# A change to a kernel

A Trainium2 kernel in Tile. Each change is traced through the code before it is run; then its result is given, and at the end why.

## The inputs

From the reference program:

~~~python
D_MODEL = 1024
BATCH = 1
SEQ = 512
DEPTH = 2
RW_HEADS = 8
RW_HEAD_DIM = 64
RW_WIDTH = RW_HEADS * RW_HEAD_DIM
RW_DECAY_RANK = 64
RW_ICLR_RANK = 64
RW_GATE_RANK = 128
RW_COLS = 3 * RW_WIDTH + RW_DECAY_RANK + RW_ICLR_RANK + RW_GATE_RANK
RW_GN_EPS = 64e-5
RET_HEADS = 4
RET_QK_DIM = 64
RET_V_DIM = 128
RET_QK_WIDTH = RET_HEADS * RET_QK_DIM
RET_V_WIDTH = RET_HEADS * RET_V_DIM
RET_COLS = 2 * RET_QK_WIDTH + 2 * RET_V_WIDTH
RET_CHUNK = 128
ROPE_BASE = 10000.0
SG_GROUPS = 4
SG_CHUNK = 128
SG_WIDTH = 512
SG_GROUP_DIM = SG_WIDTH // SG_GROUPS
SG_COLS = 2 * SG_WIDTH
N_BRANCH = 3
BRANCH_WIDTH = 512
GATE_COLS = N_BRANCH * D_MODEL
IN_COLS = RW_COLS + RET_COLS + SG_COLS + GATE_COLS
D_FF = 2816
CONV_WIDTH = 3
EPS = 1e-6
kernel_name = "hybrid_rwkv7_retention_sgu_gated_merge"
~~~

The reference program's inputs, by name, type and shape:

~~~text
x: float32 [1, 512, 1024]
norm1_g: float32 [2, 1024]
w_in: float32 [2, 1024, 7424]
rw_mu: float32 [2, 1792]
rw_w0: float32 [2, 512]
rw_w_up: float32 [2, 64, 512]
rw_a0: float32 [2, 512]
rw_a_up: float32 [2, 64, 512]
rw_g_up: float32 [2, 128, 512]
rw_k_k: float32 [2, 512]
rw_k_a: float32 [2, 512]
rw_r_k: float32 [2, 8, 64]
rw_lnx_g: float32 [2, 8, 64]
rw_lnx_b: float32 [2, 8, 64]
sg_ln_g: float32 [2, 512]
sg_ln_b: float32 [2, 512]
sg_w_s: float32 [2, 4, 128, 128]
sg_b: float32 [2, 4, 128]
w_branch: float32 [2, 3, 512, 1024]
w_out: float32 [2, 1024, 1024]
norm2_g: float32 [2, 1024]
ffn_w_up: float32 [2, 1024, 5632]
ffn_conv_w: float32 [2, 3, 5632]
ffn_conv_b: float32 [2, 5632]
ffn_w_down: float32 [2, 2816, 1024]
final_g: float32 [1024]
~~~

## The kernel

This version passes the check below. Parts that the changes do not touch are left out, as marked.

~~~python
import math
from contextlib import ExitStack, nullcontext, suppress
import numpy as np
import concourse.bass as bass
from concourse import mybir
F32 = mybir.dt.float32
F32R = mybir.dt.float32r
AF = mybir.ActivationFunctionType
ALU = mybir.AluOpType
AX = mybir.AxisListType
ADD, SUB, MUL, POW, MAX = ALU.add, ALU.subtract, ALU.mult, ALU.pow, ALU.max
L = 2
D = 1024
S = 512
NC = 4
NFF = 22
DFF = 2816
RWC, RETC, SGC = 1792, 1536, 1024
NU, NR, NFP = 31, 16, 39
FILL = (33, 3, 1)
NRAW = 3
AHEAD = {None: 2, "r": 3, "f": 3, "u": 5}
EXP_HALF = math.exp(-0.5)
PC = {}
# ... lines 25 to 29 left out
NPC = _o
CC = {}
# ... lines 32 to 35 left out
NCC = _o
class Emit:
    def __init__(self, ctx, tc, a, plan=None):
# ... lines 39 to 42 left out
        tp = lambda n, b, **k: ctx.enter_context(tc.tile_pool(name=n, bufs=b, **k))
# ... lines 44 to 51 left out
        self.cnt = 0
    def nm(self, s):
        self.cnt += 1
        return f"{s}_{self.cnt}"
    def u(self, shape=(128, 512), dt=F32, n="u"):
        return self.up.tile(list(shape), dt, name=self.nm(n), tag="u")
    def acc(self, shape=(128, 512)):
        return self.pa.tile(list(shape), F32, name=self.nm("acc"), tag="acc")
    def sm(self, shape=(128, 512)):
        return self.ps.tile(list(shape), F32, name=self.nm("sm"), tag="sm")
    def small(self, shape, n="s", bufs=None):
        kw = {} if bufs is None else {"bufs": bufs}
        return self.sp.tile(list(shape), F32, name=self.nm(n), tag=n, **kw)
    def rw(self, shape, n, bufs):
        return self.rwp.tile(list(shape), F32, name=self.nm(n), tag=n, bufs=bufs)
    def r(self, shape=(128, 512), dt=F32, n="r"):
        return self.rg.tile(list(shape), dt, name=self.nm(n), tag="r")
    def unit(self, name, l, i, c0, n=512):
        at = len(self.used)
# ... lines 71 to 84 left out
    def kept(self, i):
        if self.keep:
            self.tc.keep_in_program_order(i)
    def load(self, u):
        name, l, i, c0, n, _ = u
        raw = self.wp.tile([128, 512], F32, name=self.nm("wr"), tag="wr", bufs=NRAW)
        with self.tc.high_priority():
            self.kept(self.nc.sync.dma_start(raw[:, :n], self.a[name][l, i][:, c0:c0 + n]))
        self.raws.append(raw)
        self.nraw += 1
    def part(self, u):
        raw, n, pool = self.raws.pop(0), u[4], u[5]
        if pool is None:
            hi, lo = [self.wp.tile([128, 512], F32R, name=self.nm(t), tag=t, bufs=3) for t in ("wh", "wl")]
        else:
            hi, lo = [{"f": self.f, "r": self.r, "u": self.u}[pool](dt=F32R, n=t) for t in ("sh", "sl")]
        with self.tc.high_priority() if pool is None else nullcontext():
            self.kept(self.nc.scalar.copy(hi[:, :n], raw[:, :n]))
            self.kept(self.nc.vector.tensor_tensor(lo[:, :n], raw[:, :n], hi[:, :n], op=SUB))
        self.parts.append((hi, lo))
        self.npart += 1
    def split(self, src, al=None):
        al = al or self.u
        hi, lo = al(dt=F32R, n="hi"), al(dt=F32R, n="lo")
        self.nc.scalar.copy(hi, src)
        self.nc.vector.tensor_tensor(lo, src, hi, op=SUB)
        return hi, lo
    def mm3(self, ps, w, x, start, stop):
        (wh, wl), (xh, xl) = w, x
        def mm(*x, **y):
            i = self.nc.tensor.matmul(*x, **y)
            if self.pin:
                self.tc.keep_in_program_order(i)
        mm(ps, wh, xl, start=start, stop=False)
        mm(ps, wh, xh, start=False, stop=False)
        mm(ps, wl, xh, start=False, stop=stop)
    def matF(self, ps, w, xs):
        for _ in self.matFg(ps, w, xs):
            pass
    def matFg(self, ps, w, xs):
        K = len(xs)
        for k0 in range(0, K, 4):
            nk = min(4, K - k0)
            hi, lo = self.unit(*w[:3], w[3] + k0 * 128, nk * 128)
            for j in range(nk):
                k = k0 + j
                sl = slice(j * 128, j * 128 + 128)
                self.mm3(ps, (hi[:, sl], lo[:, sl]), xs[k], k == 0, k == K - 1)
            yield
    def colF(self, l, idx):
        ps = self.acc()
        self.matF(ps, ("wall", l, idx, 0), self.h)
        return ps
    def supK(self, l, idx):
        pss = [self.acc() for _ in range(NC)]
        for k in range(8):
            w = self.unit("wall", l, idx + k // 2, k % 2 * 512)
            xh, xl = self.h[k]
            for c in range(NC):
                cs = slice(c * 128, c * 128 + 128)
                self.mm3(pss[c], (xh[:, cs], xl[:, cs]), w, k == 0, k == 7)
            if k < 7:
                yield
        return pss
    def supT(self, l, idx):
        w = [self.unit("wall", l, idx + k // 2, k % 2 * 512) for k in range(8)]
        for c in range(NC):
            ps = self.acc()
            for k in range(8):
                (wh, wl), (xh, xl) = w[k], self.h[k]
                xh, xl = xh[:, c * 128:c * 128 + 128], xl[:, c * 128:c * 128 + 128]
                self.mm3(ps, (xh, xl), (wh, wl), k == 0, k == 7)
            yield c, ps
    def norm_z(self, st, xj, gname):
        g = self.p(gname, len(st["z"]))
        hi, lo = self.u(dt=F32R, n="hi"), self.u(dt=F32R, n="lo")
        self.kept(self.nc.scalar.activation(hi, xj, AF.Copy, scale=g))
        self.kept(self.nc.vector.scalar_tensor_tensor(lo, xj, g, hi, op0=MUL, op1=SUB))
        st["z"].append((hi, lo))
    def norm_sq(self, st, xj):
        sq = self.u(n="sq")
        self.kept(self.nc.scalar.activation(sq, xj, AF.Square))
        if st["acc"] is not None:
            self.kept(self.nc.vector.tensor_tensor(sq, st["acc"], sq, op=ADD))
        st["acc"] = sq
    def norm_new(self):
        return {"z": [], "acc": None}
    def norm_stats(self, st):
        nc = self.nc
        pt = self.sm((128, 4))
        for c in range(NC):
            self.tc.keep_in_program_order(nc.tensor.matmul(pt[:, c:c + 1], st["acc"][:, c * 128:c * 128 + 128], self.c("ones")[:, 0:1], start=True, stop=True))
        ms = self.small((128, 4), "ms")
        nc.vector.tensor_scalar(ms, pt, 1.0 / D, 1e-6, op0=MUL, op1=ADD)
        self.rsT = self.small((128, 4), "rs")
        nc.gpsimd.tensor_tensor(self.rsT, ms, self.c("mhalf")[:, 0:4], op=POW)
    def norm_rows(self):
        pb = self.sm()
        for c in range(NC):
            self.tc.keep_in_program_order(self.nc.tensor.transpose(pb[:, c * 128:c * 128 + 128], self.rsT[:, c:c + 1].to_broadcast([128, 128]), self.c("ident")))
        self.rsF = self.small((128, 512), "rsF", bufs=1)
        self.nc.scalar.copy(self.rsF, pb)
    def firstF(self, l, ids, st, at):
        self.h = st["z"]
        pss = [self.acc() for _ in ids]
        gs = [self.matFg(ps, ("wall", l, i, 0), self.h) for ps, i in zip(pss, ids)]
        self.pin = True
        for i, g in enumerate(gs + gs):
            if i == at[0]:
# ... lines 194 to 196 left out
            next(g)
        self.pin = False
        return pss
    def c(self, n):
        i = list(CC).index(n)
        end = list(CC.values())[i + 1] if i + 1 < len(CC) else NCC
        return self.con[:, CC[n]:end]
    def p(self, n, j):
        return self.pc[:, PC[n] + j:PC[n] + j + 1]
    def run(self):
        nc, tc, a, V = self.nc, self.tc, self.a, self.nc.vector
        self.con = self.cp.tile([128, NCC], F32, name="con")
        self.rst = self.cp.tile([128, 512], F32, name="rst")
        self.bonesR = self.cp.tile([128, 128], F32R, name="bonesR")
        self.ones = self.cp.tile([128, 128], F32, name="ones")
        V.memset(self.rst, 1.0)
        V.memset(self.ones, 1.0)
        nc.scalar.copy(self.small((128, 1), "ms"), self.rst[:, 0:1])
        wu = self.acc()
        for i in range(6):
            nc.tensor.matmul(wu[:, 0:256], self.rst[:, 0:128], self.rst[:, 256:512], start=True, stop=True)
        self.load_pc(0)
        st = self.norm_new()
        xs = [self.u(n="x") for _ in range(8)]
        self.keep = True
        with tc.high_priority():
            for j in range(8):
                tc.keep_in_program_order((nc.scalar if j in (1, 3) else nc.sync).dma_start(xs[j], a["xT"][:, j, :]))
                if self.plan and j in (0, 2, 3):
                    self.load(self.plan[self.nraw])
        for step in "z0 w z1 z2 w z3 w z4 z5 w z6 z7 w s0 s1 s2 w s3 s4 s5 s6 s7".split():
            if step == "w":
                if self.plan:
                    if self.nraw == self.npart:
                        self.load(self.plan[self.nraw])
                    self.part(self.plan[self.npart])
            elif step[0] == "z":
                self.norm_z(st, xs[int(step[1])], "n1")
            else:
                self.norm_sq(st, xs[int(step[1])])
        self.keep = False
        tc.keep_in_program_order(nc.scalar.dma_start(self.con, a["con"]))
        xd = [a["xT"][:, j, :] for j in range(8)]
        for l in range(L):
# ... lines 241 to 250 left out
    def load_pc(self, l):
        self.pc = self.sp.tile([128, NPC], F32, name=self.nm("pc"), tag="pc")
        self.tc.keep_in_program_order(self.nc.scalar.dma_start(self.pc, self.a["pcols"][l]))
    def mixer(self, l, nst):
        self.pool = None
        with self.tc.tile_pool(name=f"rw{l}", bufs=1) as rp:
            self.rwp = rp
            self.filler = self.fillers(l)
            st = self.rwkv(l, nst)
        for _ in self.filler:
            pass
        self.rp = self.tc.tile_pool(name=f"ff{l}", bufs=NFP)
# ... lines 263 to 277 left out
        for step in "S S 0 0 R U S 0 R 0 U S 0 0 R 0 0 R 2 2 Y 2 1 2 1 2 1 2 1 2 1 2 1 1 1".split():
            if step == "S":
                ysg.append(self.sgu_out(len(ysg)))
            elif step == "R":
                self.ret_chunk(next(chunk))
            elif step == "U":
                next(rest), next(rest)
            elif step == "Y":
                yret = self.ret_out()
            elif step == "0":
                mg.append(self.merge(l, 0, len(mg), yrw))
            elif step == "2":
                mg[m2] = self.merge(l, 2, m2, ysg, mg[m2])
                m2 += 1
# ... lines 292 to 294 left out
    def fillers(self, l):
        yield from self.gates(l)
        yield from self.ret_proj(l)
        self.ug = []
        yield from self.sgu_u(l, range(2))
    def gates(self, l):
        self.gd = {}
        for br in range(3):
            for m in range(8):
# ... lines 304 to 311 left out
                d = self.dp.tile([128, 512], F32, name=self.nm("gd"))
                self.nc.scalar.dma_start(d, t)
                self.gd[br, m] = d
                yield
    def fill(self, n, pin=False):
        self.pin = pin
        for _ in range(n):
            next(self.filler, None)
        self.pin = False
    def f(self, shape=(128, 512), dt=F32, n="a"):
        return self.fp.tile(list(shape), dt, name=self.nm(n), tag="a")
    def rwkv(self, l, nst):
        nc, V, A, a = self.nc, self.nc.vector, self.nc.scalar, self.a
        T, P = nc.tensor, nc.gpsimd
        q8 = lambda t: t.rearrange("p (c t) -> p c t", t=64)
        pcol = lambda n, w: self.pc[:, PC[n]:PC[n] + w]
        omu = self.small((128, 14), "omu", bufs=1)
        V.tensor_scalar(omu, pcol("mu", 14), -1.0, 1.0, op0=MUL, op1=ADD)
        haw = self.small((128, 8), "haw")
        V.tensor_scalar(haw, pcol("a0", 8), 0.5, None, op0=MUL)
        hka = self.small((128, 4), "hka")
        V.tensor_scalar(hka, pcol("ka", 4), 0.5, None, op0=MUL)
        oka = self.small((128, 4), "oka")
        V.tensor_scalar(oka, pcol("ka", 4), -0.5, 1.0, op0=MUL, op1=ADD)
        nkk = self.small((128, 4), "nkk")
        V.tensor_scalar(nkk, pcol("kk", 4), -0.5, None, op0=MUL)
        n2, nw = self.small((128, 32), "n2"), self.small((128, 4, 4, 2), "nw")
        wua = self.u(n="wua")
        self.tc.keep_in_program_order(nc.scalar.dma_start(wua, a["wua"][l]))
        Wh, Wl = self.split(wua)
        ids, at = ((12, 4, 0), (3, 4)) if l else ((12, 4, 0, 8), (6, 7))
        ready = dict(zip(ids, self.firstF(l, ids, nst, at)))
        def col(m):
            ps = ready.pop(m) if m in ready else self.colF(l, m)
            p = self.r(n="rwp")
            V.tensor_tensor(p, ps, self.rsF, op=MUL)
            t = self.r(n="rwc")
            A.activation(t, p, AF.Identity, scale=omu[:, m:m + 1])
            V.scalar_tensor_tensor(t[:, 1:], p[:, :511], self.p("mu", m), t[:, 1:], op0=MUL, op1=ADD)
            return t
        wa = col(12)
        A.activation(wa[0:64, :], wa[0:64, :], AF.Tanh)
        Xh, Xl = self.split(wa)
        GB = self.rwp.tile([128, 32, 128], F32, name=self.nm("GB"))
        F = self.rwp.tile([128, 4, 8], F32, name=self.nm("F"))
        ub = self.rwp.tile([128, 4, 2, 64], F32, name=self.nm("UB"))
        nc.gpsimd.memset(ub, 0.0)
        hv = [slice(0, 64), slice(64, 128)]
        AG, BK, Vf, bv = [], [], [], []
        kc, rc = [], []
        def cols3(m):
            kc.append(col(4 + m))
            rc.append(col(m))
            Vf.append(col(8 + m))
        def prep(m):
            k, r, v = kc[m], rc[m], Vf[m]
            ms = slice(m * 128, m * 128 + 128)
            pL, pA = self.sm(), self.sm()
            for i in range(3):
                w, x = (Wh, Wh, Wl)[i], (Xl, Xh, Xh)[i]
                for ks, o in ((slice(64, 128), pA), (slice(0, 64), pL)):
                    T.matmul(o, w[ks, ms], x[ks, :], start=i == 0, stop=i == 2)
            ag = self.rw((128, 2, 8, 128), "ag", 4)
            bk = self.rw((128, 8, 2, 64), "bk", 4)
            t1, t2, t3 = [self.rw((128, 2, 512), "cs", 3) for _ in range(3)]
            ld = t1[:, 0, :]
            cx = t1.rearrange("p a t -> p (a t)")[:, 504:1024].rearrange("p (c t) -> p c t", t=65)
            ci, tha = t2[:, 0, :], t2[:, 1, :]
            kkn = t3[:, 0, :]
            A.activation(kkn, k, AF.Square, scale=self.p("kk", m))
            pn = self.sm((128, 4, 2))
            for i in range(4):
                T.matmul(pn[:, i, :], kkn[:, i * 128:i * 128 + 128], self.c("bones2"), start=True, stop=True)
            V.tensor_scalar(nw[:, m], pn, 1e-24, None, op0=MAX)
            A.activation(ld, pL, AF.Tanh, scale=0.5, bias=haw[:, 4 + m:5 + m])
            V.tensor_scalar(ld, ld, -0.5 * EXP_HALF, -0.5 * EXP_HALF, op0=MUL, op1=ADD)
            V.tensor_tensor_scan(ci, self.rst, ld, 0.0, op0=MUL, op1=ADD)
            V.tensor_tensor(cx[:, :, 1:65], q8(ci), q8(ci)[:, :, 31:32].to_broadcast([128, 8, 64]), op=SUB)
            V.tensor_scalar(cx[:, :, 0:1], q8(ci)[:, :, 31:32], -1.0, None, op0=MUL)
            Eout = ci
            A.activation(q8(Eout), cx[:, :, 1:65], AF.Exp, scale=-1.0)
            A.activation(cx, cx, AF.Exp)
            Ein, Eex = cx[:, :, 1:65], cx[:, :, 0:64]
            f = F[:, m, 0:7]
            V.reciprocal(f, cx[:, 1:8, 0])
            V.tensor_tensor(f, f, cx[:, 0:7, 64], op=MUL)
            A.activation(tha, pA, AF.Tanh, scale=0.5, bias=haw[:, m:m + 1])
            for h in range(2):
                V.tensor_tensor(ag[hv[h], h, :, 64:128], q8(r)[hv[h]], Ein[hv[h]], op=MUL)
            for h in range(2):
                V.scalar_tensor_tensor(ag[hv[h], h, :, 0:64], q8(k)[hv[h]], self.p("kk", m)[hv[h]], Eex[hv[h]], op0=MUL, op1=MUL)
            V.scalar_tensor_tensor(kkn, tha, 1.0, k, op0=ADD, op1=MUL)
            A.activation(tha, tha, AF.Identity, scale=hka[:, m:m + 1], bias=oka[:, m:m + 1])
            for h in range(2):
                V.scalar_tensor_tensor(bk[hv[h], :, h, :], q8(kkn)[hv[h]], nkk[hv[h], m:m + 1], q8(Eout)[hv[h]], op0=MUL, op1=MUL)
            kp = k
            V.tensor_tensor(kp, k, tha, op=MUL)
            for h in range(2):
                V.tensor_tensor(bk[hv[h], :, 1 - h, :], q8(kp)[hv[h]], q8(Eout)[hv[h]], op=MUL)
            causal = lambda t: P.affine_select(t, t, [[0, 8], [1, 2], [1, 64]], ALU.is_ge, 0.0, base=-1, channel_multiplier=-1)
            for g in range(2):
                pgs = [self.sm((128, 4, 128)) for _ in range(2)]
                for j in range(4):
                    c = 4 * g + j
                    for h in range(2):
                        T.matmul(pgs[h][:, j, :], bk[hv[h], c, :, :].rearrange("p a t -> p (a t)"), ag[hv[h], h, c, :], start=True, stop=True)
                for h in range(2):
                    o = 1 - h
                    A.copy(GB[hv[h], 8 * m + 4 * g:8 * m + 4 * g + 4, :], pgs[h][hv[h]])
                    A.copy(ag[hv[o], h, 4 * g:4 * g + 4, :], pgs[h][hv[o]])
            for h in range(2):
                causal(GB[hv[h], 8 * m:8 * m + 8, :].rearrange("p c (a t) -> p c a t", a=2))
                causal(ag[hv[1 - h], h].rearrange("p c (a t) -> p c a t", a=2))
            d = bk[:, 0:7].rearrange("p c a t -> p c (a t)")
            P.tensor_tensor(d, d, f.unsqueeze(2).to_broadcast([128, 7, 128]), op=MUL)
            V.scalar_tensor_tensor(kp, r, self.p("rk", m), kp, op0=MUL, op1=MUL)
            kh, kl = self.split(kp, self.r)
            pbn = self.sm()
            T.matmul(pbn, self.bonesR, kl, start=True, stop=False)
            T.matmul(pbn, self.bonesR, kh, start=False, stop=True)
            V.tensor_tensor(kp, v, pbn, op=MUL)
            AG.append(ag); BK.append(bk); bv.append(kp)
        if l == 0:
            V.memset(self.rst[:, 0:512:64], 0.0)
            A.copy(self.bonesR, self.c("bones"))
        cols3(0)
        cols3(1)
        prep(0)
        cols3(2)
        prep(1)
        cols3(3)
        prep(2)
        gd = col(13)
        prep(3)
        A.activation(gd, gd, AF.Tanh, scale=0.5)
        V.tensor_scalar(gd, gd, 0.5, 0.5, op0=MUL, op1=ADD)
        for h in range(2):
            for i in range(2):
                V.reciprocal(n2[hv[h]].rearrange("p (m c i) -> p m c i", m=4, i=2)[:, :, :, i], nw[hv[i], :, :, h])
        self.solve(GB, n2)
        W, yT = [None] * 8, []
        fS = None
        po = self.tc.keep_in_program_order
        def vpair(c):
            pv = self.sm((128, 4, 128))
            for m in range(4):
                po(T.transpose(pv[:, m, :], Vf[m][:, c * 64:c * 64 + 128], self.c("ident")))
            wp = self.rw((128, 2, 4, 2, 64), "cs", 3)
            for i in range(2):
                W[c + i] = wp[:, i]
                for h in range(2):
                    A.copy(W[c + i][hv[1 - h], :, h, :], pv[hv[i], :, 64 * h:64 * h + 64])
        vpair(0)
        for h in range(2):
            P.memset(W[0][hv[h], :, h, :], 0.0)
        for c in range(8):
            if c % 2 == 0:
                y = self.r(n="y")
            elif c < 7:
                vpair(c + 1)
            w = W[c]
            if c < 7:
                pb = self.sm((128, 4, 128))
                for m in range(4):
                    po(T.transpose(pb[:, m, :], BK[m][:, c, :, :].rearrange("p a t -> p (a t)"), self.c("ident")))
                if c % 2 == 0:
                    bts = self.rw((128, 2, 4, 128), "cs", 3)
                bt = bts[:, c % 2]
                A.copy(bt, pb)
            self.fill(FILL[2], True)
            px, py = self.sm((128, 4, 64)), self.sm((128, 4, 64))
            for o, i in ((px, 0), (py, 64)):
                for m in range(4):
                    for h in range(2):
                        po(T.matmul(o[hv[h], m, :], AG[m][:, h, c, i:i + 64], w[:, m, h, :], start=m == 0, stop=i == 0, skip_group_check=True))
            A.copy(ub[hv[0], :, 0, :], px[hv[0]])
            V.tensor_copy(ub[hv[1], :, 1, :], px[hv[1]])
            self.fill(FILL[2], True)
            pu = self.sm((128, 2, 4, 64))
            for m in range(4):
                for h in range(2):
                    po(T.matmul(pu[hv[h], 0, m, :], GB[:, 8 * m + c, 0:64], ub[:, m, h, :], start=m == 0, stop=True, skip_group_check=True))
            A.copy(w[hv[0], :, 0, :], pu[hv[0], 0])
            V.tensor_copy(w[hv[1], :, 1, :], pu[hv[1], 0])
            for h in range(2):
                P.tensor_copy(ub[hv[h], :, h, :], w[hv[h], :, h, :])
            self.fill(FILL[2], True)
            if c < 7:
                for m in range(4):
                    for h in range(2):
                        po(T.matmul(pu[hv[h], 1, m, :], bt[:, m, hv[h]], w[:, m, h, :], start=False, stop=True, skip_group_check=True))
                wn = W[c + 1]
                for h in range(2):
                    d = wn[hv[h], :, h, :]
                    if c == 0:
                        V.tensor_copy(d, pu[hv[h], 1])
                    else:
                        V.tensor_tensor(d, pu[hv[h], 1], fS[hv[h]], op=ADD)
                if c < 6:
                    fS = self.rw((128, 4, 64), "fS", 2)
                    for h in range(2):
                        P.tensor_tensor(fS[hv[h]], wn[hv[h], :, h, :], F[hv[h], :, c + 1:c + 2].to_broadcast([64, 4, 64]), op=MUL)
            for m in range(4):
                for h in range(2):
                    po(T.matmul(py[hv[h], m, :], GB[:, 8 * m + c, 64:128], ub[:, m, h, :], start=False, stop=True, skip_group_check=True))
            yr = hv[c % 2]
            for h in range(2):
                A.copy(y[yr].rearrange("p (m h d) -> p m h d", h=2, d=64)[:, :, h, :], py[hv[h]])
            if c % 2 == 0:
                continue
            h8 = lambda t: t.rearrange("p (h d) -> p h d", d=64)
            s1 = self.small((128, 8), "s1")
            V.tensor_reduce(s1, h8(y), axis=AX.X, op=ADD)
            V.tensor_scalar(s1, s1, 1.0 / 64, None, op0=MUL)
            V.tensor_tensor(h8(y), h8(y), s1.unsqueeze(2).to_broadcast([128, 8, 64]), op=SUB)
            sq = self.r(n="ysq")
            A.activation(sq, y, AF.Square)
            s2 = self.small((128, 8), "s2")
            V.tensor_reduce(s2, h8(sq), axis=AX.X, op=ADD)
            V.tensor_scalar(s2, s2, 1.0 / 64, 64e-5, op0=MUL, op1=ADD)
            rs = self.small((128, 8), "rs8")
            nc.gpsimd.tensor_tensor(rs, s2, self.c("mhalf")[:, 0:8], op=POW)
            V.tensor_tensor(h8(y), h8(y), rs.unsqueeze(2).to_broadcast([128, 8, 64]), op=MUL)
            yT.append(y)
        return yT, bv, gd
    def rwkv_out(self, l, yT, bv, gd):
        nc, V, A, T, a = self.nc, self.nc.vector, self.nc.scalar, self.nc.tensor, self.a
        gw, gx = self.split(self.gup, self.f), self.split(gd, self.f)
        self.yrw = []
        for m in range(4):
            ms = slice(m * 128, m * 128 + 128)
            pt = self.sm()
            for c in range(NC):
                T.transpose(pt[:, c * 128:c * 128 + 128], yT[c][:, ms], self.c("ident"))
            t = self.f(n="yF")
            A.activation(t, pt, AF.Identity, scale=self.p("lg", m), bias=self.p("lb", m))
            V.tensor_tensor(t, t, bv[m], op=ADD)
            pg = self.sm()
            self.mm3(pg, (gw[0][:, ms], gw[1][:, ms]), gx, True, True)
            V.tensor_tensor(t, t, pg, op=MUL)
            self.yrw.append(self.split(t, self.f))
            yield
    def solve(self, G, n2):
        V, A, T = self.nc.vector, self.nc.scalar, self.nc.tensor
        flat = lambda t: t.rearrange("p t s -> p (t s)")
        grp = [slice(32 * i, 32 * i + 32) for i in range(4)]
        def diag(d):
            for i, R in enumerate(grp):
                g = G[R, :, 32 * (i % 2):32 * (i % 2) + 32]
                o, s = (d[R], g) if d is GD else (g, d[R])
                if i < 2:
                    A.copy(o, s)
                else:
                    self.nc.gpsimd.tensor_copy(o, s)
        GD = self.rw((128, 32, 32), "cs", 3)
        diag(GD)
        NS = self.rw((128, 32, 32), "cs", 3)
        TS = self.rw((128, 32, 32), "cs", 3)
        TMP = self.rwp.tile([128, 288], F32, name=self.nm("TMP"))
        V.memset(TS, 0.0)
        V.memset(flat(TS)[:, 0:1024:33], 1.0)
        V.transpose(NS, GD.rearrange("p u t -> p t u"))
        nu = TMP[:, 256:288]
        V.transpose(nu, n2)
        V.tensor_tensor(NS, NS, nu.unsqueeze(1).to_broadcast([128, 32, 32]), op=MUL)
        for k in range(31):
            r, c = 31 - k, k + 1
            tmp = TMP[:, :r * c].rearrange("p (r c) -> p r c", c=c)
            V.tensor_tensor(tmp, NS[:, k + 1:, k:k + 1].to_broadcast([128, r, c]),
                            TS[:, k:k + 1, :c].to_broadcast([128, r, c]), op=MUL)
            V.tensor_tensor(TS[:, k + 1:, :c], TS[:, k + 1:, :c], tmp, op=ADD)
        V.tensor_tensor(TS, TS, nu.unsqueeze(2).to_broadcast([128, 32, 32]), op=MUL)
        TD = self.rw((128, 32, 32), "cs", 3)
        V.transpose(TD.rearrange("p u s -> p s u"), TS.rearrange("p t s -> p s t"))
        TT = self.rw((128, 32, 32), "cs", 3)
        V.transpose(TT.rearrange("p u t -> p t u"), TS)
        diag(TT)
        lo = [slice(64 * h, 64 * h + 32) for h in range(2)]
        hi = [slice(64 * h + 32, 64 * h + 64) for h in range(2)]
        self.fill(FILL[0])
        for g in range(2):
            self.fill(FILL[1], g > 0)
            us = range(16 * g, 16 * g + 16)
            zs = self.r((128, 16, 32), n="zs")
            z = [self.sm((128, 16, 32)) for _ in range(2)]
            for i, u in enumerate(us):
                for h in range(2):
                    T.matmul(z[h][hi[h], i, :], G[lo[h], u, 32:64], TD[lo[h], u, :], start=True, stop=True)
            for h in range(2):
                A.copy(zs[hi[h]], z[h][hi[h]])
            self.fill(FILL[2], True)
            pt = [self.sm((128, 16, 32)) for _ in range(2)]
            for i, u in enumerate(us):
                for h in range(2):
                    T.matmul(pt[h][lo[h], i, :], zs[hi[h], i, :], TT[hi[h], u, :], start=True, stop=True)
            for h in range(2):
                A.copy(G[lo[h], 16 * g:16 * g + 16, 32:64], pt[h][lo[h]])
    def ret_proj(self, l):
        nc, V, A, a = self.nc, self.nc.vector, self.nc.scalar, self.a
        pss = yield from self.supK(l, 14)
        self.ro, self.vt, self.yg, self.R = [], [], [], None
        for c, ps in enumerate(pss):
            if c % 2 == 0:
                tab = [self.u((128, 2, 256), n="tab") for _ in range(2)]
                for i in range(2):
                    nc.scalar.dma_start(tab[i], a["rot"][:, i, c:c + 2, :])
            s = self.u(n="qs")
            A.activation(s, ps, AF.Identity, scale=self.rsT[:, c:c + 1])
            src = s.rearrange("p (h e d) -> p h e d", e=2, d=32)
            Cc, Ss = [t[:, c % 2, :].rearrange("p (h d) -> p h d", d=32) for t in tab]
            o = self.u(n="ro")
            ov = o.rearrange("p (h e d) -> p h e d", e=2, d=32)
            b = self.u((128, 8, 2, 32), n="rb_")
            V.tensor_tensor(ov, src, Cc.unsqueeze(2).to_broadcast([128, 8, 2, 32]), op=MUL)
            V.tensor_tensor(b[:, :, 0, :], src[:, :, 1, :], Ss, op=MUL)
            V.tensor_tensor(b[:, :, 1, :], src[:, :, 0, :], Ss, op=MUL)
            V.tensor_tensor(ov[:, :, 0, :], ov[:, :, 0, :], b[:, :, 0, :], op=SUB)
            V.tensor_tensor(ov[:, :, 1, :], ov[:, :, 1, :], b[:, :, 1, :], op=ADD)
            self.ro.append(o)
        yield
        pss = yield from self.supK(l, 18)
        for c, ps in enumerate(pss):
            t = self.u(n="vt")
            A.activation(t, ps, AF.Identity, scale=self.rsT[:, c:c + 1])
            self.vt.append(t)
        yield
        pss = yield from self.supK(l, 22)
        for c, ps in enumerate(pss):
            g, th = self.u(n="sgg"), self.u(n="sth")
            A.activation(g, ps, AF.Identity, scale=self.rsT[:, c:c + 1])
            A.activation(th, g, AF.Tanh, scale=0.5)
            V.scalar_tensor_tensor(g, th, 1.0, g, op0=ADD, op1=MUL)
            self.yg.append(g)
        yield
    def ret_heads(self):
        A, V, T = self.nc.scalar, self.nc.vector, self.nc.tensor
        self.qB, self.kF = [], []
        for j in range(2):
            row = [self.r((128, 2, 2, 128), n="qB") for _ in range(2)]
            for q in row:
                for h in range(2):
                    self.nc.gpsimd.memset(q[64 * h:64 * h + 64, :, 1 - h, :], 0.0)
            self.qB.append(row)
        for j in range(4):
            pt = self.sm((128, 4, 128))
            for c in range(NC):
                T.transpose(pt[:, c, :], self.ro[c][:, j * 128:j * 128 + 128], self.c("ident"))
            if j < 2:
                for i in range(2):
                    for h in range(2):
                        hs = slice(64 * h, 64 * h + 64)
                        (A.copy if h else V.tensor_copy)(self.qB[j][i][hs, :, h, :], pt[hs, 2 * i:2 * i + 2, :])
            else:
                t = self.r((128, 4, 128), n="kF")
                A.copy(t, pt)
                self.kF.append(t)
    def ret_chunk(self, c):
        nc, V, A, T = self.nc, self.nc.vector, self.nc.scalar, self.nc.tensor
# ... lines 670 to 672 left out
        for j in range(2):
            pS = self.sm((128, 2, 128))
            T.matmul(pS, self.kF[j][:, c, :], q[j], start=True, stop=True)
            sc = self.u((128, 2, 128), n="sc")
            V.tensor_tensor(sc, pS, self.c("rmask")[:, 256 * j:256 * j + 256].rearrange("p (h i) -> p h i", i=128), op=MUL)
            scs.append(sc)
        for j in range(2):
            pO = self.sm((128, 2, 128))
            if c > 0:
                for h in range(2):
                    T.matmul(pO[:, h, :], q[j][:, h, :], R[:, j, :], start=h == 0, stop=False, skip_group_check=True)
            for h in range(2):
                hs = slice((2 * j + h) * 128, (2 * j + h) * 128 + 128)
                T.matmul(pO[:, h, :], scs[j][:, h, :], v[:, hs], start=c == h == 0, stop=True, skip_group_check=True)
            y = self.u((128, 2, 128), n="ry")
            A.copy(y, pO)
            sq = self.u((128, 2, 128), n="rsq")
            A.activation(sq, y, AF.Square)
# ... lines 691 to 693 left out
            rr = self.small((128, 2), "rrr")
            nc.gpsimd.tensor_tensor(rr, ss, self.c("mhalf")[:, 0:2], op=POW)
            for h in range(2):
                o = g[:, (2 * j + h) * 128:(2 * j + h) * 128 + 128]
                V.scalar_tensor_tensor(o, y[:, h, :], rr[:, h:h + 1], o, op0=MUL, op1=MUL)
        if c < NC - 1:
            kd = self.r((128, 4, 64), n="kd")
            V.tensor_tensor(kd, self.ro[c][:, 256:512].rearrange("p (h d) -> p h d", d=64),
                            self.c("kdec").unsqueeze(2).to_broadcast([128, 4, 64]), op=MUL)
            pk = self.sm((128, 4, 128))
            for j in range(2):
                T.matmul(pk[:, 2 * j:2 * j + 2, :], kd[:, 2 * j:2 * j + 2, :].rearrange("p h d -> p (h d)"), v[:, j * 256:j * 256 + 256], start=j == 0, stop=True, skip_group_check=True)
            Rn = self.small((128, 2, 128), "R")
            for h in range(2):
# ... lines 708 to 714 left out
    def ret_out(self):
        out = []
        for h in range(4):
            pt = self.sm()
            for c in range(NC):
                self.nc.tensor.transpose(pt[:, c * 128:c * 128 + 128], self.yg[c][:, h * 128:h * 128 + 128], self.c("ident"))
            out.append(self.split(pt, self.f))
        return out
    def sgu_v(self, l):
        nc, V, A, a = self.nc, self.nc.vector, self.nc.scalar, self.a
        self.vg = []
        for c, ps in self.supT(l, 30):
# ... lines 727 to 734 left out
            rs = self.small((128, 1), "brs")
            nc.gpsimd.tensor_tensor(rs, ve, self.c("mhalf")[:, 0:1], op=POW)
            V.tensor_scalar(v, v, mv[:, 0:1], rs[:, 0:1], op0=SUB, op1=MUL)
            self.vg.append(v)
            yield
    def sgu_u(self, l, gs):
        for g in gs:
            pu = self.acc()
            f = self.matFg(pu, ("wall", l, 26 + g, 0), self.h)
            next(f)
            yield
            next(f)
            ug = self.u(n="sgu")
            self.nc.vector.tensor_tensor(ug, pu, self.rsF, op=MUL)
            self.nc.scalar.activation(ug, ug, AF.Gelu)
            self.ug.append(ug)
            yield
    def sgu_bias(self):
        nc, V = self.nc, self.nc.vector
        bs, ws = self.bs, self.ws
        pb = self.sm((128, 4, 128))
        nc.tensor.matmul(pb, self.ones, ws, start=True, stop=True)
        for g in range(4):
            V.scalar_tensor_tensor(bs[:, g, :], pb[:, g, :], self.p("sb", g), bs[:, g, :], op0=MUL, op1=ADD)
    def sgu_out(self, g):
        V, T = self.nc.vector, self.nc.tensor
        pm = self.sm((128, 4, 128))
        for c in range(NC):
            T.matmul(pm[:, c, :], self.vg[c][:, g * 128:g * 128 + 128], self.ws[:, g, :], start=True, stop=True)
        t = self.u((128, 4, 128), n="sgm")
        V.scalar_tensor_tensor(t, pm, self.p("sg", g), self.bs[:, g, :].unsqueeze(1).to_broadcast([128, 4, 128]), op0=MUL, op1=ADD)
        t2 = t.rearrange("p c i -> p (c i)")
        V.tensor_tensor(t2, t2, self.ug[g], op=MUL)
        return self.split(t2, self.f)
    def merge(self, l, br, m, y, sum=None, add=None):
        nc = self.nc
        t = self.f(n="gth")
        nc.gpsimd.dma_start(t, self.gd[br, m])
        ps = self.acc()
        self.matF(ps, ("wall", l, 58 + br * 4 + m // 2, m % 2 * 512), y)
        nc.vector.scalar_tensor_tensor(t, t, 1.0, ps, op0=ADD, op1=MUL)
        if sum is None:
            return t
        (add or nc.gpsimd).tensor_tensor(sum, sum, t, op=ADD)
        return sum
    def wout(self, l, mg, xd, st):
        nc, V = self.nc, self.nc.vector
# ... lines 782 to 792 left out
    def ffn_up(self, l, st):
        nc, V, A = self.nc, self.nc.vector, self.nc.scalar
        nt = [0]
        def at():
            nt[0] += 1
            return (self.f if nt[0] <= NFP else self.r)(dt=F32R, n="ah")
        act = []
        first = self.firstF(l, (78, 79, 80), st, (3, 4))
        for i in range(NFF):
# ... lines 802 to 815 left out
            V.tensor_tensor(th, th, v, op=MUL)
            hi, lo = at(), at()
            A.copy(hi, th)
            V.tensor_tensor(lo, th, hi, op=SUB)
            act.append((hi, lo))
        return act
    def ffn_down(self, l, act, x, st):
        nc, V = self.nc, self.nc.vector
# ... lines 824 to 826 left out
        for m in range(8):
            if l == L - 1 and m == 7:
                break
            ps = self.acc()
# ... lines 831 to 835 left out
            if l < L - 1:
                d = self.dp.tile([128, 512], F32, name=self.nm("xd"))
                nc.gpsimd.dma_start(d, x[m])
                xd.append(d)
        return x, xd
    def finish(self, l, act, x, acc):
        nc, V, A, T = self.nc, self.nc.vector, self.nc.scalar, self.nc.tensor
        self.pool = "u"
        w = [self.unit("wdn", l, 7, k * 512, min(512, DFF - k * 512)) for k in range(6)]
        po = self.tc.keep_in_program_order
        pt = self.sm((128, 4))
        hs = [slice(0, 256), slice(256, 512)]
        pss = [self.acc((128, 256)) for _ in range(2)]
        def prod(h, k0, k1):
            for k in range(k0, k1):
                ks = slice(k % 4 * 128, k % 4 * 128 + 128)
                (wh, wl), (xh, xl) = w[k // 4], act[k]
                self.mm3(pss[h], (wh[:, ks], wl[:, ks]), (xh[:, hs[h]], xl[:, hs[h]]), k == 0, k == NFF - 1)
        def square(h):
            xi = x[7][:, hs[h]]
            po(V.scalar_tensor_tensor(xi, pss[h], 0.5, xi, op0=MUL, op1=ADD))
            sq = self.u((128, 256), n="sq")
            A.activation(sq, xi, AF.Square)
            return sq
        def stats(h, sq):
            for e in range(2):
                c = 2 * h + e
                po(T.matmul(pt[:, c:c + 1], sq[:, 128 * e:128 * e + 128], self.c("ones"), start=False, stop=True, skip_group_check=True))
            ms, rs = self.small((128, 2), "ms"), self.small((128, 2), "rs")
            po(V.tensor_scalar(ms, pt[:, 2 * h:2 * h + 2], 1.0 / D, 1e-6, op0=MUL, op1=ADD))
            nc.gpsimd.tensor_tensor(rs, ms, self.c("mhalf")[:, 0:2], op=POW)
            return rs
        def out(h, rs):
            pb = self.sm((128, 256))
            for e in range(2):
                po(T.transpose(pb[:, 128 * e:128 * e + 128], rs[:, e:e + 1].to_broadcast([128, 128]), self.c("ident")))
            return pb
        def scale(h, pb, js):
            for j in js:
                t = self.u((128, 256), n="o")
                po(V.scalar_tensor_tensor(t, x[j][:, hs[h]], self.p("fg", j), pb, op0=MUL, op1=MUL))
                (nc.sync if j % 2 else nc.scalar).dma_start(self.a["out"][:, j, hs[h]], t)
        self.pin = True
        prod(0, 0, 8)
        for c in range(NC):
            po(T.matmul(pt[:, c:c + 1], acc[:, 128 * c:128 * c + 128], self.c("ones"), start=c == 0, stop=False, skip_group_check=True))
        prod(0, 8, NFF)
        sq = square(0)
# ... lines 884 to 891 left out
_INV_FREQ = [float.fromhex(s) for s in (
# ... lines 893 to 923 left out
def _chunks(w):
    K, N = w.shape
    return w.reshape(K // 128, 128, N // 128, 128).transpose(2, 1, 0, 3).reshape(N // 128, 128, K)
def _tblock(w):
    return w.reshape(4, 2, 128, 512).transpose(0, 2, 1, 3).reshape(4, 128, 1024)
def _cols(v):
    return v.reshape(-1, 128).T
# ... lines 931 to 964 left out
def kernel(**inputs):
# ... lines 966 to 970 left out
    for last in (False, True):
        nc = _bacc.Bacc("TRN2", target_bir_lowering=False, num_devices=1)
        args = {n: nc.dram_tensor(n, v.shape, F32, kind="ExternalInput").ap() for n, v in arrays.items()}
        args["out"] = nc.dram_tensor("out", (128, 8, S), F32, kind="ExternalOutput").ap()
# ... lines 975 to 984 left out
~~~

## The check

Each version is built for the chip and then run in the instruction-level simulator with its race detector on. The run must end, and the outputs must be finite and agree with the reference within bounds. A version can fail by a data race, a semaphore race, a deadlock, NaN or inf, wrong values, a read of memory that it has not written, or a refusal by the build. The simulator fills memory that was never written with NaN and refuses most reads of bytes that still belong to an earlier tile. Tile gives a tile its slot at its first write; tiles of one tag take their slots in the order in which the code first writes them, while other ready work may be reordered; a deadlock over slots is found when the kernel is built. The race detector takes semaphore waits and drains, with what follows from them, as order. Queue order serves between TensorE's matmuls and transposes, except in the row-tile case below; on another engine it does not order a compute instruction's write after an earlier compute instruction's read, whatever the distance. It also counts as data races, when nothing orders them, two engines on one PSUM bank and 32-partition quadrant, reads included; two matmuls from different row tiles of one tiling mode into one bank and quadrant; and two Pool instructions in which different Q7 cores both read or both write the same 16 partitions, the cores being counted from each operand's start partition. A wait on an engine's compute instruction covers its earlier compute instructions. Most reads of SBUF or PSUM bytes last written under another tensor's name are refused, padding included.

## Change 1, to the kernel above

~~~diff
--- before.py
+++ after.py
@@ -354,8 +354,7 @@
         Xh, Xl = self.split(wa)
         GB = self.rwp.tile([128, 32, 128], F32, name=self.nm("GB"))
         F = self.rwp.tile([128, 4, 8], F32, name=self.nm("F"))
-        ub = self.rwp.tile([128, 4, 2, 64], F32, name=self.nm("UB"))
-        nc.gpsimd.memset(ub, 0.0)
+        xb = self.rwp.tile([128, 4, 64], F32, name=self.nm("XB"))
         hv = [slice(0, 64), slice(64, 128)]
         AG, BK, Vf, bv = [], [], [], []
         kc, rc = [], []
@@ -467,7 +466,8 @@
         for c in range(8):
             if c % 2 == 0:
                 y = self.r(n="y")
-            elif c < 7:
+            self.fill(FILL[2], True)
+            if c % 2 and c < 7:
                 vpair(c + 1)
             w = W[c]
             if c < 7:
@@ -478,45 +478,48 @@
                     bts = self.rw((128, 2, 4, 128), "cs", 3)
                 bt = bts[:, c % 2]
                 A.copy(bt, pb)
+            pxy = self.sm((128, 2, 4, 64))
+            px, py = pxy[:, 0], pxy[:, 1]
+            for m in range(4):
+                for h in range(2):
+                    po(T.matmul(py[hv[1 - h], m, :], AG[m][:, h, c, 64:128], w[:, m, h, :], start=m == 0, stop=False, skip_group_check=True))
+            for m in range(4):
+                for h in range(2):
+                    po(T.matmul(px[hv[h], m, :], AG[m][:, h, c, 0:64], w[:, m, h, :], start=False, stop=True, skip_group_check=True))
+            A.copy(xb[hv[0]], px[hv[0]])
+            V.tensor_copy(xb[hv[1]], px[hv[1]])
             self.fill(FILL[2], True)
-            px, py = self.sm((128, 4, 64)), self.sm((128, 4, 64))
-            for o, i in ((px, 0), (py, 64)):
-                for m in range(4):
+            pu, pn = self.sm((128, 4, 64)), self.sm((128, 4, 64))
+            for m in range(4):
+                if c < 7:
                     for h in range(2):
-                        po(T.matmul(o[hv[h], m, :], AG[m][:, h, c, i:i + 64], w[:, m, h, :], start=m == 0, stop=i == 0, skip_group_check=True))
-            A.copy(ub[hv[0], :, 0, :], px[hv[0]])
-            V.tensor_copy(ub[hv[1], :, 1, :], px[hv[1]])
+                        po(T.matmul(pn[hv[h], m, :], bt[hv[1 - h], m, hv[h]], w[hv[1 - h], m, h, :], start=m == 0, stop=False, skip_group_check=True))
+                for h in range(2):
+                    po(T.matmul(pu[hv[h], m, :], GB[hv[h], 8 * m + c, 0:64], xb[hv[h], m, :], start=m == 0, stop=True, skip_group_check=True))
+            A.copy(w[hv[0], :, 0, :], pu[hv[0]])
+            V.tensor_copy(w[hv[1], :, 1, :], pu[hv[1]])
             self.fill(FILL[2], True)
-            pu = self.sm((128, 2, 4, 64))
             for m in range(4):
-                for h in range(2):
-                    po(T.matmul(pu[hv[h], 0, m, :], GB[:, 8 * m + c, 0:64], ub[:, m, h, :], start=m == 0, stop=True, skip_group_check=True))
-            A.copy(w[hv[0], :, 0, :], pu[hv[0], 0])
-            V.tensor_copy(w[hv[1], :, 1, :], pu[hv[1], 0])
-            for h in range(2):
-                P.tensor_copy(ub[hv[h], :, h, :], w[hv[h], :, h, :])
-            self.fill(FILL[2], True)
+                if c < 7:
+                    for h in range(2):
+                        po(T.matmul(pn[hv[h], m, :], bt[hv[h], m, hv[h]], w[hv[h], m, h, :], start=False, stop=True, skip_group_check=True))
+                for h in range(2):
+                    po(T.matmul(py[hv[1 - h], m, :], GB[hv[h], 8 * m + c, 64:128], w[hv[h], m, h, :], start=False, stop=True, skip_group_check=True))
             if c < 7:
-                for m in range(4):
-                    for h in range(2):
-                        po(T.matmul(pu[hv[h], 1, m, :], bt[:, m, hv[h]], w[:, m, h, :], start=False, stop=True, skip_group_check=True))
                 wn = W[c + 1]
                 for h in range(2):
                     d = wn[hv[h], :, h, :]
                     if c == 0:
-                        V.tensor_copy(d, pu[hv[h], 1])
+                        V.tensor_copy(d, pn[hv[h]])
                     else:
-                        V.tensor_tensor(d, pu[hv[h], 1], fS[hv[h]], op=ADD)
+                        V.tensor_tensor(d, pn[hv[h]], fS[hv[h]], op=ADD)
                 if c < 6:
                     fS = self.rw((128, 4, 64), "fS", 2)
                     for h in range(2):
                         P.tensor_tensor(fS[hv[h]], wn[hv[h], :, h, :], F[hv[h], :, c + 1:c + 2].to_broadcast([64, 4, 64]), op=MUL)
-            for m in range(4):
-                for h in range(2):
-                    po(T.matmul(py[hv[h], m, :], GB[:, 8 * m + c, 64:128], ub[:, m, h, :], start=False, stop=True, skip_group_check=True))
             yr = hv[c % 2]
             for h in range(2):
-                A.copy(y[yr].rearrange("p (m h d) -> p m h d", h=2, d=64)[:, :, h, :], py[hv[h]])
+                A.copy(y[yr].rearrange("p (m h d) -> p m h d", h=2, d=64)[:, :, h, :], py[hv[1 - h]])
             if c % 2 == 0:
                 continue
             h8 = lambda t: t.rearrange("p (h d) -> p h d", d=64)
@@ -554,6 +557,7 @@
     def solve(self, G, n2):
         V, A, T = self.nc.vector, self.nc.scalar, self.nc.tensor
         flat = lambda t: t.rearrange("p t s -> p (t s)")
+        po = self.tc.keep_in_program_order
         grp = [slice(32 * i, 32 * i + 32) for i in range(4)]
         def diag(d):
             for i, R in enumerate(grp):
@@ -596,16 +600,18 @@
             z = [self.sm((128, 16, 32)) for _ in range(2)]
             for i, u in enumerate(us):
                 for h in range(2):
-                    T.matmul(z[h][hi[h], i, :], G[lo[h], u, 32:64], TD[lo[h], u, :], start=True, stop=True)
-            for h in range(2):
-                A.copy(zs[hi[h]], z[h][hi[h]])
+                    po(T.matmul(z[h][(hi, lo)[i % 2][h], i, :], G[lo[h], u, 32:64], TD[lo[h], u, :], start=True, stop=True))
+            for h in range(2):
+                for e in range(2):
+                    A.copy(zs[hi[h], e::2], z[h][(hi, lo)[e][h], e::2])
             self.fill(FILL[2], True)
             pt = [self.sm((128, 16, 32)) for _ in range(2)]
             for i, u in enumerate(us):
                 for h in range(2):
-                    T.matmul(pt[h][lo[h], i, :], zs[hi[h], i, :], TT[hi[h], u, :], start=True, stop=True)
-            for h in range(2):
-                A.copy(G[lo[h], 16 * g:16 * g + 16, 32:64], pt[h][lo[h]])
+                    po(T.matmul(pt[h][(lo, hi)[i % 2][h], i, :], zs[hi[h], i, :], TT[hi[h], u, :], start=True, stop=True))
+            for h in range(2):
+                for e in range(2):
+                    A.copy(G[lo[h], 16 * g + e:16 * g + 16:2, 32:64], pt[h][(lo, hi)[e][h], e::2])
     def ret_proj(self, l):
         nc, V, A, a = self.nc, self.nc.vector, self.nc.scalar, self.a
         pss = yield from self.supK(l, 14)
~~~

### Trace

1. The hunks in order.
- Hunk 1: `ub` [128,4,2,64] and its Pool memset go. `xb` [128,4,64] comes in, with no memset.
- Hunk 2: one `self.fill(FILL[2], True)` moves to the top of the `c` loop, ahead of `vpair(c + 1)`.
- Hunk 3: `px` and `py` share one "sm" tile `pxy` (128,2,4,64). `py` is written at `hv[1 - h]`. `pu` and `pn` become two "sm" tiles. Their matmuls and the last `py` matmuls contract over 64 partitions instead of 128. The Pool copy into `ub` goes. `y` reads `py[hv[1 - h]]`.
- Hunk 4: `po` is defined in `solve`.
- Hunk 5: the outputs of `z[h]` and `pt[h]` alternate between `hi[h]` and `lo[h]` with `i % 2`, and the evacuation copies use stride 2.

2. Hunk 1, first reads of `xb`. `A.copy(xb[hv[0]], px[hv[0]])` and `V.tensor_copy(xb[hv[1]], px[hv[1]])` write both halves, all 4×64 columns, in every trip before `xb[hv[h], m, :]` is read. The zero half of `ub` used to cancel the other head's rows of `GB`. The new matmul reads only `GB[hv[h], 8 * m + c, 0:64]` against `xb[hv[h]]`, so it needs no zeros and forms the same product. SBUF shrinks by 1 KiB per partition.

3. Hunk 5, `solve`, which runs before the chunk loop. For h=0, both operands of the `z` matmul start at partition 0 (`lo[0]`) and the output is `z[0]`. For h=1 they start at 64 and the output is `z[1]`. Each PSUM tile is therefore fed by one row tile only, and `z[0]` and `z[1]` are separate live tiles of 16×32×4 = 2048 bytes, one bank each.
- i=0 writes `z[0]` partitions 32..63, column block 0. i=1 writes partitions 0..31, block 1. i=15 writes 0..31, block 15.
- The copy for e=0 reads `z[h][hi[h], 0::2]` and the copy for e=1 reads `z[h][lo[h], 1::2]`. These are exactly the written blocks, 8 each, and `zs[hi[h]]` is filled for all 16.
- `pt[0]` is fed from row 32 (`hi[0]`) and `pt[1]` from row 96. Even i lands in `lo[h]`, odd i in `hi[h]`. For g=1, e=1 the destination `G[lo[h], 17:32:2, 32:64]` has 8 entries, u=17..31, matching `1::2`.
- Every matmul has `start=True, stop=True`, so nothing accumulates and cleared bits cost nothing.
- The copies shift partitions by 32 with a 32-partition span, both starts on quadrant boundaries.
This hunk shows neither an index fault nor a bank fault.

4. Hunk 2 and slots. The number of fills per trip stays at three. The "cs" tag still gets `wp` and `bts` in the same order. The "sm" tiles per trip were pv, pb, px, py, pu and are now pv, pb, pxy, pu, pn. At most pxy, pu and pn are live together, as px, py and pu were. `pb` is released by `A.copy(bt, pb)`, which does not need any later tile. The pool's `bufs` is in `__init__`, which is left out. The printed lines ask for no more slots than before.

5. Written-bits in `pxy`, one bank of 2×4×64×4 = 2048 bytes.
- m=0, h=0 writes `py` partitions 64..127 with `start=True` and clears the bank on quadrants 2 and 3. m=0, h=1 clears quadrants 0 and 1.
- m=1..3 of `py`, then all `px` matmuls with `start=False`, meet clear bits on their own columns and overwrite.
- No later `start=True` falls in this bank, so the final `py` matmuls find set bits and add.
- These first matmuls all contract over 128 partitions (`AG[m][:, h, c, ...]`, `w[:, m, h, :]`), so queue order on TensorE serves between them.

6. Two engines on `pxy`. In the `xb` copies ScalarE reads quadrants 0 and 1, VectorE reads 2 and 3. The later `py` writes share the bank with these reads, but they are accesses by different engines within one tile, which Tile serializes. They also depend on `w`, which depends on `pu`, which depends on both `xb` copies. That order holds.

7. `pu`. Trip c=0, m=0: h=0 has operands at row 0 and writes partitions 0..63; h=1 has operands at row 64 and writes partitions 64..127. These are different row tiles in one bank but on disjoint quadrants. For m=1..3 the pairing is unchanged: quadrants 0 and 1 of `pu` see only row tile 0, quadrants 2 and 3 only row tile 64. The check counts bank and quadrant together, so `pu` is clean.

8. `pn`. Does one quadrant receive two row tiles?
- First group: `pn[hv[h], m, :]` from `bt[hv[1 - h], m, hv[h]]` and `w[hv[1 - h], m, h, :]`. For h=0 this is row tile 64 into partitions 0..63.
- Second group: `pn[hv[h], m, :]` from `bt[hv[h], m, hv[h]]` and `w[hv[h], m, h, :]`. For h=0 this is row tile 0 into partitions 0..63.
Both groups have K=64 and M=64, so the tiling mode is the same. The row tiles differ and the bank and quadrant are the same. The Trainium skill, in PSUM — Partial Sum Buffer, states that different row tiles cannot access one bank together and that software has to synchronise them. Queue order alone is not accepted here, so a semaphore chain is needed.

9. Is there such a chain? In the first group the order is, for each m, `pn` h=0, `pn` h=1, `pu` h=0, `pu` h=1, all under `po`. The last four are `pn`(3,0), `pn`(3,1), `pu`(3,0), `pu`(3,1).
- `A.copy(w[hv[0], :, 0, :], pu[hv[0]])` reads all four m, so it waits at least on `pu`(3,0). A wait on an engine's compute instruction covers its earlier compute instructions, so both `pn`(3,·) and every earlier `pn` write are covered.
- The second-group matmul h=0 reads `w[hv[0], m, 0, :]` and waits on that copy. The h=1 matmul waits on `V.tensor_copy(w[hv[1], :, 1, :], pu[hv[1]])`, which follows `pu`(3,1).
The chain TensorE, copy, TensorE orders every first-group `pn` write before the second group. The suspicion of step 8 closes on these two copies. It holds for c=0 through c=6; c=7 has no `pn` matmul.

10. Inside the second group. `pn` h=0 is row 0 into quadrants 0 and 1, h=1 is row 64 into 2 and 3. `py[hv[1 - h]]` h=0 is row 0 into quadrants 2 and 3 of `pxy`, h=1 is row 64 into 0 and 1. `pn` and `pxy` are different banks, and each quadrant of each bank keeps one row tile across m=0..3. Against the K=128 writes of step 5 the tiling mode differs, and the chain through `xb` and `w` of step 6 orders them as well.

11. Values.
- `pn` = `bt[other half]`ᵀ·`w[other half]` + `bt[own half]`ᵀ·`w[own half]`, the old 128-row contraction split in two. The other half holds V from `vpair` and is not altered in the trip; the own half is read after the `pu` copy. Bits: m=0 starts clear both halves, m=1..3 overwrite, the second group adds.
- The last `py` term used `ub`, a copy of `w[hv[h], :, h, :]` with zeros elsewhere. It now reads that slice directly.
- `py` for head h sits at `hv[1 - h]` in both writes and in the `y` copy, which has 64 partitions on each side.
- `d = wn[hv[h], :, h, :]` takes `pn[hv[h]]`; for c=7 `pn` is never touched.

12. The removed Pool copy carried the wait of the `py` matmuls on `ub`. They now wait on the `w` copies. The write of `w[hv[h]]` after its reads by the `px` and `py` matmuls is a tracked dependency, also implied through `pu`.

13. Weighing. No fault follows from the printed lines. The riskiest new access is the accumulation into `pn[hv[h], m, :]` from row tile `hv[1 - h]` and then `hv[h]`. It is closed by `A.copy(w[hv[0], :, 0, :], pu[hv[0]])` and its VectorE twin, because the `pn` writes are issued ahead of the last `pu` writes. The remaining risks are a row-tile race counted across a reused "sm" slot and the never-written `pn` at c=7. The forecast is a pass.

Verdict before the run: it passes the check (chance of passing: 77 in 100).

### Result

The version passed the check.

## Why change 1 passed

A near version failed with a data race:

~~~text
PsumBankConflict: PSUM bank conflict (core 0): PE WRITE(sm_466_2335) and the earlier PE WRITE(sm_466_2335) both use PSUM bank 7, partitions 0-31, and nothing orders them: the earlier instruction is PE instruction #1145 and engine PE is only synchronized with PE instructions through #1144. PSUM collision: two Tensor Engine matmuls from different row tiles (stationary operands at SBUF partitions 64 and 0, tiling mode 64x64) write the same PSUM bank quadrant (partitions 0-63 and 0-63) without ordering. The PE array runs different row tiles of one tiling mode concurrently; on trn2 this is NRT error 1004 (PSUM_COLLISION) at 4 or more fp32 columns per matmul and silently wrong sums at 1-2 columns. [cut]
~~~

From that version to this one:

~~~diff
--- before.py
+++ after.py
@@ -492,9 +492,9 @@
             pu, pn = self.sm((128, 4, 64)), self.sm((128, 4, 64))
             for m in range(4):
-                for h in range(2):
-                    po(T.matmul(pu[hv[h], m, :], GB[hv[h], 8 * m + c, 0:64], xb[hv[h], m, :], start=m == 0, stop=True, skip_group_check=True))
                 if c < 7:
                     for h in range(2):
                         po(T.matmul(pn[hv[h], m, :], bt[hv[1 - h], m, hv[h]], w[hv[1 - h], m, h, :], start=m == 0, stop=False, skip_group_check=True))
+                for h in range(2):
+                    po(T.matmul(pu[hv[h], m, :], GB[hv[h], 8 * m + c, 0:64], xb[hv[h], m, :], start=m == 0, stop=True, skip_group_check=True))
             A.copy(w[hv[0], :, 0, :], pu[hv[0]])
             V.tensor_copy(w[hv[1], :, 1, :], pu[hv[1]])
~~~

The riskiest place is `pn[hv[h], m, :]`, which is written from row tile `hv[1 - h]` and later from row tile `hv[h]`. The check's description sets the rule: queue order does not serve across row tiles of one tiling mode in one bank and quadrant, and a wait on an engine's compute instruction covers its earlier compute instructions. The Trainium skill, PSUM — Partial Sum Buffer, states the hazard for the chip.

The order inside the `m` loop keeps it right. The `pn` matmuls stand before the `pu` matmuls. `A.copy(w[hv[0], :, 0, :], pu[hv[0]])` therefore waits on `pu`(3,0), which covers both `pn`(3,·), and the second group reads that `w`.

The near version issued `pu` first, so the two `pn` matmuls of m=3 came after everything the copies wait on. The message fits this: PE was synchronized "through #1144" and the earlier write was #1145, the next instruction, with stationary operands at partitions 64 and 0 and outputs on 0-63. Likely #1144 is `pu`(3,1), #1145 is `pn`(3,0) from `bt[hv[1 - h], m, hv[h]]`, and the later write is `pn`(0,0) of the second group. At 64 columns per matmul, the message gives error 1004. The passing version on a chip: not run.

The trace in hindsight. The forecast was right. Steps 8 and 9 decided it. Step 8 named the two row tiles on `pn`, and step 9 closed the risk by the issue order `pn`, `pn`, `pu`, `pu` and the two `w` copies, which is the order the near version lacked. Step 4 is false in its count of slots. Before the change `px` was last read by the two copies into `ub`, neither of which depends on the `pu` of its trip, so only two of `px`, `py` and `pu` had to be live together. Now `pxy`, `pu` and `pn` must all be live, so the chunk loop asks for one more "sm" slot than before. Step 3 overstates one point: only the copies with e=1 shift partitions by 32, and those with e=0 do not shift.

Step 4 rested on the "sm" `bufs` in the left-out `__init__`; the build accepted the slots. The result settles both doubts of step 13: no row-tile race was reported across a reused "sm" slot, and the unwritten `pn` at c=7, which no instruction touches, was accepted.

To carry over. When a 128-row contraction is split into two 64-row matmuls from different row tiles that accumulate into one PSUM bank and quadrant, find the wait or the explicit drain between the two groups. For a wait, check that the last matmul of the first group is the TensorE matmul that this wait names or is issued before it.
